# A change to a kernel

A Trainium2 kernel in Tile for eight cores. Each change is traced through the code before it is run; then its result is given, and at the end why.

## The inputs

From the reference program:

~~~python
D_MODEL = 1024
BATCH = 1
SEQ = 2048
DEPTH = 1
CHUNK = 64
QBLK = 128
MIX_WIDTH = D_MODEL
DIFF_QK_DIM = 64
DIFF_V_DIM = 2 * DIFF_QK_DIM
DIFF_HEADS = (MIX_WIDTH // 2) // DIFF_V_DIM
SB_DIM = 64
SB_HEADS = (MIX_WIDTH // 2) // SB_DIM
NUM_BUCKETS = 32
MAX_DISTANCE = 128
D_FF = ((8 * D_MODEL + 3 * 256 - 1) // (3 * 256)) * 256
EPS = 1e-6
DIFF_Q_COLS = DIFF_HEADS * 2 * DIFF_QK_DIM
DIFF_V_COLS = DIFF_HEADS * DIFF_V_DIM
SB_COLS = SB_HEADS * SB_DIM
IN_COLS = 2 * DIFF_Q_COLS + DIFF_V_COLS + 3 * SB_COLS
SPLIT_POINTS = (DIFF_Q_COLS, 2 * DIFF_Q_COLS, 2 * DIFF_Q_COLS + DIFF_V_COLS,
                2 * DIFF_Q_COLS + DIFF_V_COLS + SB_COLS,
                2 * DIFF_Q_COLS + DIFF_V_COLS + 2 * SB_COLS)
kernel_name = "hymba_diffattn_stickbreaking_block"
_drawn_inputs = setup_float32
def setup_float32(seed: int = 0) -> dict:
    key = jax.random.key(0)
    ks = jax.random.split(key, 20)
    f32 = jnp.float32
    def gain(k, shape):
        return 1.0 + 0.05 * jax.random.normal(k, shape, f32)
    return {
        "x": jax.random.normal(ks[0], (BATCH, SEQ, D_MODEL), f32),
        "norm1_w": gain(ks[1], (DEPTH, D_MODEL)),
        "w_in": jax.random.normal(ks[2], (DEPTH, D_MODEL, IN_COLS), f32) * D_MODEL ** -0.5,
        "q_norm_w": gain(ks[3], (DEPTH, DIFF_QK_DIM)),
        "k_norm_w": gain(ks[4], (DEPTH, DIFF_QK_DIM)),
        "lambda_q1": 0.1 * jax.random.normal(ks[5], (DEPTH, DIFF_QK_DIM), f32),
        "lambda_k1": 0.1 * jax.random.normal(ks[6], (DEPTH, DIFF_QK_DIM), f32),
        "lambda_q2": 0.1 * jax.random.normal(ks[7], (DEPTH, DIFF_QK_DIM), f32),
        "lambda_k2": 0.1 * jax.random.normal(ks[8], (DEPTH, DIFF_QK_DIM), f32),
        "diff_out_norm_w": gain(ks[9], (DEPTH, DIFF_V_DIM)),
        "sb_out_norm_w": gain(ks[10], (DEPTH, SB_DIM)),
        "w_out": jax.random.normal(ks[11], (DEPTH, MIX_WIDTH, D_MODEL), f32) * MIX_WIDTH ** -0.5,
        "norm2_w": gain(ks[12], (DEPTH, D_MODEL)),
        "w_gate": jax.random.normal(ks[13], (DEPTH, D_MODEL, D_FF), f32) * D_MODEL ** -0.5,
        "w_up": jax.random.normal(ks[14], (DEPTH, D_MODEL, D_FF), f32) * D_MODEL ** -0.5,
        "w_down": jax.random.normal(ks[15], (DEPTH, D_FF, D_MODEL), f32) * D_FF ** -0.5,
        "rel_bias": 0.5 * jax.random.normal(ks[16], (NUM_BUCKETS, DIFF_HEADS), f32),
    }
def setup_float32(seed=0):
    import zlib
    import numpy as np
    out = dict(_drawn_inputs(seed))
    spreads = {}
    factors = {'lambda_q1': 8.0, 'lambda_k2': 3.289}
    for name, (base, spread) in spreads.items():
        noise = np.random.default_rng([zlib.crc32(name.encode()), seed]).standard_normal(out[name].shape)
        drawn = base * np.exp(spread * noise) if base else spread * noise
        out[name] = __import__('jax').numpy.asarray(drawn.astype(out[name].dtype))
    for name, factor in factors.items():
        out[name] = (out[name] * factor).astype(out[name].dtype)
    return out
def setup_inputs():
    return {k: jnp.asarray(v).astype(jnp.bfloat16) for k, v in setup_float32(0).items()}
~~~

## The kernel

This version passes the check below. Parts that the changes do not touch are left out, as marked.

~~~python
import numpy as np
import concourse.bass as bass
import concourse.tile as tile
from concourse import mybir
from concourse.kernels.custom_comms.mesh import (
    tile_mesh_allgather_device,
    tile_mesh_alltoall_device,
)
AF = mybir.ActivationFunctionType
ALU = mybir.AluOpType
AX = mybir.AxisListType
BF = mybir.dt.bfloat16
F32 = mybir.dt.float32
GROUPS = [list(range(8))]
EPS = 1e-6
NEG = -30000.0
DEBUG = True
def input_shard_spec():
    return {"rel_bias": (None, ("core_a", "core_b"))}
def _bucket(rel):
    nb, max_exact, max_distance = 16, 8, 128
    ret = (rel > 0).astype(np.int64) * nb
    n = np.abs(rel)
    nf = np.maximum(n, 1).astype(np.float32)
    large = max_exact + (
        np.log(nf / np.float32(max_exact))
        / np.float32(np.log(max_distance / max_exact))
        * np.float32(nb - max_exact)
    ).astype(np.int64)
    large = np.minimum(large, nb - 1)
    return ret + np.where(n < max_exact, n, large)
def _constants():
    import ml_dtypes
    bf = ml_dtypes.bfloat16
    ident = np.eye(128, dtype=np.float32)
    rev = ident[:, ::-1]
    p = np.arange(128)
    k = 127 - np.arange(128)
    sbmask = np.where(k[None, :] >= p[:, None], NEG, 0.0)
    cst = np.concatenate([ident, rev, sbmask], axis=1).astype(bf)
    s = np.arange(384)
    onehot = (_bucket(127 - s)[None, :] == np.arange(32)[:, None]).astype(bf)
    comp = np.repeat((np.arange(8) % 2)[:, None], 128, axis=1).astype(np.float32)
    return cst, onehot, comp
class Plan:
    ENGINES = ("PE", "ACT", "DVE", "POOL", "SP", "NONE")
    def __init__(self, slots, t0=0.0):
        self.slots = {k: [t0] * n for k, n in slots.items()}
        self.tasks = []
        self.t0 = t0
        self.holders = {}
    def add(self, eng, cost, fn, deps=(), prio=0.0, acq=(), rel=(), lat=0.0, after=0.0):
        t = {
            "eng": eng, "cost": cost, "fn": fn, "deps": [d for d in deps if d is not None],
            "prio": (prio, len(self.tasks)), "acq": acq, "rel": rel, "lat": lat, "after": after,
            "end": None,
        }
        self.tasks.append(t)
        return t
    def run(self):
        free = {e: self.t0 for e in self.ENGINES}
        pending = list(self.tasks)
        users = {}
        for t in self.tasks:
# ... lines 65 to 68 left out
        while pending:
            best = None
            for e in self.ENGINES:
                cands = []
                for t in pending:
                    if t["eng"] != e or any(d["end"] is None for d in t["deps"]):
                        continue
                    r = max(free[e], t["after"])
                    for d in t["deps"]:
                        same = d["eng"] == e
                        gap = 0.0 if same and e == "PE" else (0.07 if same else 0.2)
                        r = max(r, d["end"] + d["lat"] + gap)
                    ok = True
                    for pool, _ in t["acq"]:
                        if not self.slots[pool]:
                            ok = False
                            break
                        r = max(r, min(self.slots[pool]))
                    if ok:
                        cands.append((r, t))
                if not cands:
                    continue
                te = min(c[0] for c in cands)
                near = [c for c in cands if c[0] <= te + 0.04]
                c = min(near, key=lambda c: c[1]["prio"])
                if best is None or c[0] < best[0]:
                    best = (c[0], c[1], e)
            if best is None:
                for t in pending[:400]:
                    if all(d["end"] is not None for d in t["deps"]):
                        print("STUCK", t["eng"], t["fn"].__qualname__[-60:], t["prio"], t["acq"])
                print("STUCK", self.slots)
            assert best is not None, "no schedulable task"
            start, t, e = best
            for pool, key in t["acq"]:
                s = self.slots[pool]
                s.remove(min(s))
            t["end"] = start + t["cost"]
            if e != "NONE":
                free[e] = t["end"]
            for r in t["rel"]:
                users[r] -= 1
                last[r] = max(last.get(r, 0.0), t["end"])
                if users[r] == 0:
                    self.slots[r[0]].append(last[r] + 0.2)
# ... lines 114 to 118 left out
    def report(self):
        import collections
        nb = int(max(t["end"] for t in self.order) / 10) + 1
        for e in self.ENGINES[:4]:
            h = [0.0] * nb
# ... lines 124 to 128 left out
        for t in self.order:
            n = t["fn"].__qualname__.split("kernel.<locals>.")[-1].split(".")[0] if t["fn"] else "gate"
            a = g.setdefault((n, t["prio"][0]), [1e9, 0])
            a[0] = min(a[0], t["end"] - t["cost"]); a[1] = max(a[1], t["end"])
        for k, v in g.items():
            print("PLAN", k, round(v[0], 1), round(v[1], 1))
def kernel(tc, ins, outs):
# ... lines 136 to 145 left out
    wvec_d = nc.dram_tensor("k_wvec", [1, 384], BF)
    from contextlib import ExitStack
    with ExitStack() as es:
        const = es.enter_context(tc.sbuf_pool(name="const", bufs=1))
        wpool = es.enter_context(tc.sbuf_pool(name="weights", bufs=1))
        pj_cm = tc.sbuf_pool(name="proj", bufs=1, side="right")
        pj = pj_cm.__enter__()
        attn_cm = tc.sbuf_pool(name="attn", bufs=1)
        work_cm = tc.sbuf_pool(name="work", bufs=3)
        small = es.enter_context(tc.sbuf_pool(name="small", bufs=4))
        attn = attn_cm.__enter__()
        work = work_cm.__enter__()
        ps_s = es.enter_context(tc.psum_pool(name="ps_s", bufs=4))
        ps_pd = es.enter_context(tc.psum_pool(name="ps_pd", bufs=1))
        ps_ps = es.enter_context(tc.psum_pool(name="ps_ps", bufs=1))
        ps_d = es.enter_context(tc.psum_pool(name="ps_d", bufs=2))
        xres = [const.tile([128, 1024], BF, name=f"x{h}") for h in range(2)]
        def load_x(h):
            nc.sync.dma_start(
                out=xres[h][:], in_=x[0, bass.ds(pid * 128 + h * 1024, 128), :]
            )
        ET = mybir.EngineType
        ENG = {ET.PE, ET.Activation, ET.DVE, ET.Pool, ET.SP}
# ... lines 169 to 171 left out
        mhalf = const.tile([128, 16], F32, name="mhalf")
        nc.vector.memset(mhalf[:], -0.5)
        warm = const.tile([128, 1], F32, name="warm")
        nc.scalar.activation(warm[:], mhalf[:, 0:1], AF.Tanh)
        cst = const.tile([128, 384], BF, name="cst")
        nc.scalar.dma_start(out=cst[:], in_=cst_d[:, :])
        ident, rev, sbmask = (cst[:, k * 128 : (k + 1) * 128] for k in range(3))
        w1t = pj.tile([128, 8], BF, name="w1t")
        nc.scalar.dma_start(out=w1t[:], in_=ins["norm1_w"][0, :].rearrange("(c p) -> p c", p=128))
        revf = pj.tile([128, 128], F32, name="revf")
        nc.scalar.dma_start(out=revf[:], in_=revf_d[:, :])
        win = pj.tile([128, 8, 448], BF, name="win")
        hd = pid // 2
# ... lines 185 to 192 left out
        ):
            nc.sync.dma_start(
                out=win[:, :, dst : dst + width], in_=wv[:, :, bass.ds(src, width)]
            )
        load_x(1)
        relb = const.tile([32, 1], BF, name="relb")
        nc.sync.dma_start(out=relb[:], in_=ins["rel_bias"][:, :])
        oneh = pj.tile([32, 384], BF, name="oneh")
        nc.sync.dma_start(out=oneh[:], in_=onehot_d[:, :])
        qkw = const.tile([64, 2], BF, name="qkw")
        nc.sync.dma_start(out=qkw[:, 0:1], in_=ins["q_norm_w"][0, :].unsqueeze(1))
        nc.sync.dma_start(out=qkw[:, 1:2], in_=ins["k_norm_w"][0, :].unsqueeze(1))
        lamv = const.tile([128, 4, 64], BF, name="lamv")
        for n, nm in enumerate(("lambda_q1", "lambda_k1", "lambda_q2", "lambda_k2")):
            nc.sync.dma_start(out=lamv[:, n, :], in_=ins[nm][0:1, :].to_broadcast([128, 64]))
        comp = const.tile([128, 1], F32, name="comp")
        nc.sync.dma_start(out=comp[:], in_=comp_d[bass.ds(pid, 1), :].rearrange("o p -> p o"))
        b15 = const.tile([128, 1], BF, name="b15")
        nc.sync.dma_start(out=b15[:], in_=ins["rel_bias"][15:16, :].to_broadcast([128, 1]))
        wsb = const.tile([128, 64], BF, name="wsb")
        nc.sync.dma_start(out=wsb[:], in_=ins["sb_out_norm_w"][0:1, :].to_broadcast([128, 64]))
        wdo = const.tile([128, 128], BF, name="wdo")
        nc.sync.dma_start(out=wdo[:], in_=ins["diff_out_norm_w"][0:1, :].to_broadcast([128, 128]))
        def scale_win(eng, dst, width):
            eng.tensor_tensor(
                out=win[:, :, dst : dst + width], in0=win[:, :, dst : dst + width],
                in1=w1t[:].unsqueeze(2).to_broadcast([128, 8, width]), op=ALU.mult,
            )
        qtd = attn.tile([128, 16, 128], BF, name="qtd")
        qts = attn.tile([128, 16, 128], BF, name="qts")
        ktd = attn.tile([128, 16, 128], BF, name="ktd")
        kt = attn.tile([128, 16, 128], BF, name="kt")
        vt = attn.tile([128, 16, 194], BF, name="vt")
        send = [attn.tile([128, 8, 192], BF, name=f"send{h}") for h in range(2)]
        NF = 3
        fac = [attn.tile([128, 514], F32, name=f"fac{n}") for n in range(NF)]
        nc.vector.memset(qtd[64:128, :, :], 0.0)
        nc.vector.memset(qts[0:64, :, :], 0.0)
        nc.gpsimd.memset(ktd[64:128, :, :], 1.0)
        nc.vector.memset(vt[:, :, 192:193], 1.0)
        for n in range(NF):
            nc.vector.memset(fac[n][:, 0:1], 1.0)
        ones1 = pj.tile([1, 1], F32, name="ones1")
        nc.vector.memset(ones1[:], 1.0)
        pieces = ((0, 0, 4), (0, 4, 8), (1, 0, 8))
        uT = [pj.tile([128, 8, (b - a) * 128], BF, name=f"uT{n}") for n, (h, a, b) in enumerate(pieces)]
        ssall = [pj.tile([1, 8, 128], F32, name=f"ssall{h}") for h in range(2)]
        rcol = const.tile([128, 16], F32, name="rcol")
        ecol = const.tile([128, 16], F32, name="ecol")
        with tc.collective(
            replica_groups=GROUPS, shared_outs=[t[:] for t in uT + ssall], sems=5
        ) as cc:
            def flip(half):
                pt = ps_s.tile([128, 8, 128], BF, name="s")
                for c in range(8):
                    nc.tensor.transpose(
                        pt[:, c, :], xres[half][:, c * 128 : (c + 1) * 128], rev
                    )
                return pt
            def cast(n, mine):
                cc.remote_dma_broadcast_einops(
                    uT[n][:], mine[:].rearrange("p c t -> p (c t)"),
                    remote_sem=cc.sems[n], repeat="R p f -> S p R f",
                )
            def square(half):
                sqj = pj.tile([128, 1024], BF, name="sqj")
                ss = small.tile([128, 1], F32, name="ss1")
                nc.scalar.activation(sqj[:], xres[half][:], AF.Square, accum_out=ss[:])
                return ss
            def row(half, ss):
                prow = ps_d.tile([128, 512], F32, name="pd")
                nc.tensor.matmul(prow[0:1, 0:128], lhsT=ss[:], rhs=revf[:], start=True, stop=True)
                srow = pj.tile([1, 128], F32, name="srow", bufs=2)
                nc.vector.tensor_copy(srow[:], prow[0:1, 0:128])
                cc.remote_dma_broadcast_einops(
                    ssall[half][:], srow[:], remote_sem=cc.sems[3 + half],
                    repeat="R p f -> S p R f",
                )
            mines = [
                pj.tile([128, c1 - c0, 128], BF, name=f"mine{n}")
                for n, (h, c0, c1) in enumerate(pieces)
            ]
            pt = flip(0)
            nc.vector.tensor_copy(mines[0][:], pt[:, 0:4, :])
            nc.scalar.copy(mines[1][:], pt[:, 4:8, :])
            cast(0, mines[0])
            cast(1, mines[1])
            scale_win(nc.vector, 0, 64)
            scale_win(nc.gpsimd, 64, 64)
            scale_win(nc.vector, 128, 64)
            ss = square(0)
            row(0, ss)
            scale_win(nc.gpsimd, 192, 64)
            scale_win(nc.vector, 256, 64)
            scale_win(nc.vector, 320, 128)
            pt = flip(1)
            nc.vector.tensor_copy(mines[2][:, 0:4, :], pt[:, 0:4, :])
            nc.scalar.copy(mines[2][:, 4:8, :], pt[:, 4:8, :])
            cast(2, mines[2])
            ss = square(1)
            row(1, ss)
            for n in range(3):
                cc.wait_inc(cc.sems[n], 16, acquire=[uT[n][:]])
            for half in range(2):
                cc.wait_inc(cc.sems[3 + half], 16, acquire=[ssall[half][:]])
        qkf = const.tile([64, 2], F32, name="qkf")
        wqk = const.tile([64, 1], F32, name="wqk")
        lprod = const.tile([128, 2, 64], F32, name="lprod")
        lsum = const.tile([128, 2], F32, name="lsum")
        lexp = const.tile([128, 2], F32, name="lexp")
        lam1 = const.tile([128, 1], F32, name="lam1")
        coef = const.tile([128, 1], F32, name="coef")
        wdf = const.tile([128, 128], F32, name="wdf")
        wrow = pj.tile([1, 384], BF, name="wrow")
        tb = const.tile([128, 256], BF, name="tb")
        b15f = const.tile([128, 1], F32, name="b15f")
        K = {}
        def k_wqk():
            nc.vector.tensor_copy(qkf[:], qkw[:])
            nc.vector.tensor_scalar(
                out=wqk[:], in0=qkf[:, 0:1], scalar1=qkf[:, 1:2], scalar2=0.125,
                op0=ALU.mult, op1=ALU.mult,
            )
        def k_lam():
            lv = lamv[:].rearrange("p (g t) d -> p g t d", t=2)
            nc.vector.tensor_mul(lprod[:], lv[:, :, 0, :], lv[:, :, 1, :])
            nc.vector.tensor_reduce(out=lsum[:], in_=lprod[:], axis=AX.X, op=ALU.add)
        def k_exp():
            nc.scalar.activation(lexp[:], lsum[:], AF.Exp)
        def k_coef():
            nc.vector.tensor_scalar(
                out=lam1[:], in0=lexp[:, 0:1], scalar1=lexp[:, 1:2], scalar2=1.0 + (0.8 - 0.6),
                op0=ALU.subtract, op1=ALU.add,
            )
            nc.vector.tensor_scalar(
                out=coef[:], in0=lam1[:], scalar1=comp[:], scalar2=-1.0,
                op0=ALU.mult, op1=ALU.mult,
            )
            nc.vector.tensor_scalar(
                out=coef[:], in0=coef[:], scalar1=1.0, scalar2=None, op0=ALU.add
            )
            nc.vector.tensor_scalar(
                out=wdf[:], in0=wdo[:], scalar1=1.0 - (0.8 - 0.6), scalar2=None, op0=ALU.mult
            )
            nc.vector.tensor_copy(b15f[:], b15[:])
        def k_bias():
            K["pw"] = ps_s.tile([128, 512], F32, name="s")
            nc.tensor.matmul(
                K["pw"][0:1, 0:384], lhsT=relb[:], rhs=oneh[:], start=True, stop=True
            )
        def k_row():
            nc.vector.tensor_copy(wrow[:], K["pw"][0:1, 0:384])
        def k_hankel():
            nc.sync.dma_start(out=wvec_d[:, :], in_=wrow[:])
            wap = wvec_d[:, :]
            hank = bass.AP(tensor=wap.tensor, offset=wap.offset, ap=[[1, 128], [1, 256]])
            nc.sync.dma_start(out=tb[:], in_=hank)
        def k_mask():
            nc.vector.memset(tb[0:64, 0:64], NEG)
        RS = {}
        def row_sums(half):
            pc = RS[half] = ps_s.tile([128, 512], F32, name="s")
            for m in range(8):
                nc.tensor.matmul(
                    pc[:, m : m + 1],
                    lhsT=ssall[half][0:1, m, :],
                    rhs=ones1[:], start=True, stop=True,
                )
        def row_ms(half):
            sl = slice(half * 8, half * 8 + 8)
            pc = RS[half]
            ms = RS[half, "m"] = small.tile([128, 8], F32, name="ms_x")
            nc.vector.tensor_scalar(
                out=ms[:], in0=pc[:, 0:8], scalar1=1.0 / 1024, scalar2=EPS,
                op0=ALU.mult, op1=ALU.add,
            )
            nc.vector.tensor_scalar(
                out=ecol[:, sl], in0=ms[:], scalar1=EPS, scalar2=None, op0=ALU.mult
            )
        def row_pow(half):
            sl = slice(half * 8, half * 8 + 8)
            nc.gpsimd.tensor_tensor(
                out=rcol[:, sl], in0=RS[half, "m"][:], in1=mhalf[:, 0:8], op=ALU.pow
            )
        wg = wpool.tile([128, 8, 2816], BF, name="wg")
        wu = wpool.tile([128, 8, 2816], BF, name="wu")
        landed = const.tile([128, 1], BF, name="landed")
        def k_mark():
            K["mark"] = nc.gpsimd.tensor_copy(landed[:], uT[2][:, 7, 1023:1024])
        def k_weights():
            wgv = ins["w_gate"][0].rearrange("(c p) f -> p c f", p=128)
            wuv = ins["w_up"][0].rearrange("(c p) f -> p c f", p=128)
            for q in range(4):
                sl = slice(q * 704, (q + 1) * 704)
                for dst, src in ((wg, wgv), (wu, wuv)):
                    dma = nc.sync.dma_start(out=dst[:, :, sl], in_=src[:, :, sl])
                    tc.add_manual_dep(
                        dma.ins, K["mark"].ins.name,
                        mybir.DependencyInfo(
                            mybir.DependencyClass.Sync, mybir.DependencyReason.DATA
                        ),
                        reason="bulk weights after the gather",
                    )
        head.__exit__(None, None, None)
        pl = Plan(
            {"s": 4, "po": 1, "pv": 1, "pd": 2, "fac": NF, "pb": 3, "a": 3, "at": 3, "e": 3,
             "qkn": 3, "tt": 2, "o": 2, "obd": 2},
            t0=0.0,
        )
        add = pl.add
        def pe(n):
            return n / 1950.0
        def act(n, extra=0.0):
            return n / 1200.0 + 0.06 + extra
        def rms(ss_task, ss, n, width, tag, prio, box, key, eps=EPS):
            def ms():
                t = small.tile([128, width], F32, name="ms_" + tag)
                nc.vector.tensor_scalar(
                    out=t[:], in0=box[ss][:], scalar1=1.0 / n, scalar2=eps,
                    op0=ALU.mult, op1=ALU.add,
                )
                box[key + "m"] = t
            def pw():
                r = small.tile([128, width], F32, name="rs_" + tag)
                nc.gpsimd.tensor_tensor(
                    out=r[:], in0=box[key + "m"][:], in1=mhalf[:, 0:width], op=ALU.pow
                )
                box[key] = r
            a = add("DVE", 0.07, ms, [ss_task], prio)
            return add("POOL", 0.6, pw, [a], prio)
        kready, qready, vready, dready, pj_last = {}, {}, {}, {}, []
        def project(b, prio):
            half, blk = divmod(b, 8)
            if half == 0:
                uv = [uT[c // 4][:, blk, (c % 4) * 128 : (c % 4) * 128 + 128] for c in range(8)]
            else:
                uv = [uT[2][:, blk, c * 128 : c * 128 + 128] for c in range(8)]
            B = {}
            pool, tag = (ps_s, "s") if b in (2, 3) else (ps_d, "pd")
            key = (tag, f"proj{b}")
            def mm(c0):
                def f():
                    if c0 == 0:
                        B["pp"] = pool.tile([128, 512], F32, name=tag)
                    for c in range(c0, c0 + 2):
                        nc.tensor.matmul(
                            B["pp"][:, 0:448], lhsT=uv[c], rhs=win[:, c, :],
                            start=(c == 0), stop=(c == 7),
                        )
                return f
            m = None
            for c0 in (0, 2, 4, 6):
                m = add("PE", pe(896), mm(c0), [m], -2.5 if b < 4 and c0 < 4 else prio,
                        acq=[key] if c0 == 0 else (),
                        after=9.0 if half else (3.0 if c0 > 2 else 0.0))
            def qk():
                return B["pp"][:, 0:256].rearrange("p (g e d) -> p g e d", g=2, e=2)
            def f_sq():
                B["sq"] = small.tile([128, 2, 64], F32, name="sqqk", bufs=2)
                nc.scalar.activation(B["sq"][:], qk()[:, :, 0, :], AF.Square)
            def f_ss():
                B["ss"] = small.tile([128, 2], F32, name="ssqk")
                nc.vector.tensor_reduce(out=B["ss"][:], in_=B["sq"][:], axis=AX.X, op=ALU.add)
            def f_cp():
                B["qkn"] = work.tile([128, 2, 2, 64], BF, name="qkn")
                nc.scalar.activation(
                    B["qkn"][:, :, 1, :], qk()[:, :, 1, :], AF.Copy, scale=rcol[:, b : b + 1]
                )
            def f_v():
                nc.scalar.activation(
                    vt[:, b, 0:192], B["pp"][:, 256:448], AF.Copy, scale=rcol[:, b : b + 1]
                )
            def f_qkn():
                nc.vector.tensor_tensor(
                    out=B["qkn"][:, :, 0, :], in0=qk()[:, :, 0, :],
                    in1=B["r"][:].unsqueeze(2).to_broadcast([128, 2, 64]), op=ALU.mult,
                )
            sq = add("ACT", 0.16, f_sq, [m], prio)
            cp = add("ACT", 0.25, f_cp, [m, rs_task[b // 8]], prio, acq=[("qkn", b)], rel=[key])
            ss = add("DVE", 0.2, f_ss, [sq], prio)
            vready[b] = add("ACT", 0.31, f_v, [m, rs_task[b // 8]], prio, rel=[key])
            r = rms(ss, "ss", 64, 2, "qk", prio, B, "r", ecol[:, b : b + 1])
            qn = add("DVE", 0.2, f_qkn, [r, cp], prio, rel=[key])
            ks = ("s", f"pt{b}")
            def f_t():
                B["pt"] = ps_s.tile([128, 8, 128], BF, name="s")
                nc.tensor.transpose(B["pt"][:, 0, :], B["qkn"][:, 0].rearrange("p e d -> p (e d)"), rev)
                nc.tensor.transpose(B["pt"][:, 1, :], B["qkn"][:, 1].rearrange("p e d -> p (e d)"), ident)
            tr = add("PE", 0.22, f_t, [qn], prio, acq=[ks], rel=[("qkn", b)])
            def f_qd():
                nc.vector.tensor_scalar(
                    out=qtd[0:64, b, :], in0=B["pt"][0:64, 0, :], scalar1=wqk[:], scalar2=None,
                    op0=ALU.mult,
                )
            def f_qs():
                nc.scalar.copy(qts[64:128, b, :], B["pt"][64:128, 0, :])
            def f_k():
                nc.scalar.copy(kt[:, 15 - b, :], B["pt"][:, 1, :])
            def f_kd():
                nc.gpsimd.tensor_copy(ktd[0:64, 15 - b, :], kt[0:64, 15 - b, :])
            qd = add("DVE", 0.19, f_qd, [tr, k1], prio, rel=[ks])
            qs = add("ACT", 0.16, f_qs, [tr], prio, rel=[ks])
            k = add("ACT", 0.16, f_k, [tr], prio, rel=[ks])
            kd = add("POOL", 0.2, f_kd, [k], prio)
            qready[b], kready[b], dready[b] = qs, k, [qd, kd]
            pj_last.append(tr)
        nfac, chain = [0], {}
        sent = {}
        def stick(i, prio):
            half, blk = divmod(i, 8)
            n = i + 1
            B = {}
            prev_scan, prev_key, prev_pv = None, None, None
            for c0 in range(0, n, 4):
                cw = min(4, n - c0)
                prev_scan, prev_key, prev_pv = stick_chunk(
                    i, n, c0, cw, prio, B, prev_scan, prev_key, prev_pv
                )
            def f_sq():
                B["sqo"] = small.tile([128, 64], F32, name="sqo", bufs=2)
                B["sso"] = small.tile([128, 1], F32, name="sso")
                nc.scalar.activation(B["sqo"][:], B["po"][:], AF.Square, accum_out=B["sso"][:])
            def f_cp():
                B["ob"] = small.tile([128, 64], F32, name="ob", bufs=2)
                nc.scalar.copy(B["ob"][:], B["po"][:])
            def f_send():
                nc.vector.scalar_tensor_tensor(
                    out=send[half][:, blk, 128:192], in0=B["ob"][:], scalar=B["r"][:],
                    in1=wsb[:], op0=ALU.mult, op1=ALU.mult,
                )
            sq = add("ACT", 0.2, f_sq, [prev_pv], -3.0, rel=[("po", i)])
            cp = add("ACT", 0.11, f_cp, [prev_pv], -3.0, rel=[("po", i)])
            r = rms(sq, "sso", 64, 1, "so", prio, B, "r")
            sent["s", i] = add("DVE", 0.15, f_send, [r, cp], prio)
        def stick_chunk(i, n, c0, cw, prio, B, prev_scan, prev_key, prev_pv):
            w = cw * 128
            kb = 15 - i + c0
            C = {}
# ... lines 531 to 537 left out
            def f_z():
                z = C["z"] = ps_s.tile([128, 512], F32, name="s")
# ... lines 540 to 554 left out
            def f_th():
                nc.scalar.activation(fb[:, 1 : 1 + w], C["z"][:, 0:w], AF.Tanh, scale=-0.0625)
            def f_f():
                nc.gpsimd.tensor_scalar(
                    out=fb[:, 1 : 1 + w], in0=fb[:, 1 : 1 + w], scalar1=0.5, scalar2=0.5,
                    op0=ALU.mult, op1=ALU.add,
                )
            def f_scan():
                pb = work.tile([128, 514], F32, name="pb")
                init = 1.0 if first else B["pb"][:, 512:513]
                nc.vector.tensor_tensor_scan(
                    out=pb[:, 0 : 1 + w], data0=fb[:, 0 : 1 + w], data1=fb[:, 0 : 1 + w],
                    initial=init, op0=ALU.mult, op1=ALU.bypass,
                )
                B["pb"] = C["pb"] = pb
            def f_sub():
                a = C["a"] = work.tile([128, 512], BF, name="a")
                pb = C["pb"]
                nc.vector.tensor_tensor(
                    out=a[:, 0:w], in0=pb[:, 0:w], in1=pb[:, 1 : 1 + w], op=ALU.subtract
                )
            def f_t():
                pt = C["pt"] = ps_s.tile([128, 8, 128], BF, name="s")
                for t in range(cw):
                    nc.tensor.transpose(pt[:, t, :], C["a"][:, t * 128 : (t + 1) * 128], ident)
            def f_at():
                C["at"] = work.tile([128, 4, 128], BF, name="at")
                nc.scalar.copy(C["at"][:, 0:cw, :], C["pt"][:, 0:cw, :])
            def f_pv():
                if first:
                    B["po"] = ps_ps.tile([128, 64], F32, name="po")
                for t in range(cw):
                    j = i - c0 - t
                    nc.tensor.matmul(
                        B["po"][:], lhsT=C["at"][:, t, :], rhs=vt[:, j, 0:64],
                        start=(first and t == 0), stop=(lastc and t == cw - 1),
                    )
# ... lines 592 to 608 left out
        def diff(i, prio, gate):
            half, blk = divmod(i, 8)
            n = i + 1
            B = {}
            chunks = [[i, i - 1] if i else [i]]
            far = list(range(i - 2, -1, -1))
            chunks += [far[m : m + 4] for m in range(0, len(far), 4)]
            done, pv = 0, None
            for ci, blks in enumerate(chunks):
                pv = diff_chunk(i, n, ci, blks, done, B, prio, pv, gate)
                done += len(blks)
            def f_ob():
                B["ob"] = small.tile([128, 129], F32, name="obd", bufs=2)
                nc.scalar.copy(B["ob"][:], B["pv"][:])
            def f_rl():
                rl = B["rl"] = small.tile([128, 1], F32, name="rl")
                nc.vector.reciprocal(rl[:], B["ob"][:, 128:129])
            def f_send():
                nc.vector.tensor_scalar(
                    out=send[half][:, blk, 0:128], in0=B["ob"][:, 0:128], scalar1=B["rl"][:],
                    scalar2=coef[:], op0=ALU.mult, op1=ALU.mult,
                )
            t = add("ACT", 0.17, f_ob, [pv], -3.0, rel=[("pv", i)], acq=[("obd", i)])
            t = add("DVE", 0.08, f_rl, [t], -3.0)
            sent["d", i] = add("DVE", 0.2, f_send, [t], -3.0, rel=[("obd", i)])
        def diff_chunk(i, n, ci, blks, done, B, prio, prev_pv, gate):
            w = len(blks) * 128
            C = {}
            sk, ek = ("s", f"l{i}_{ci}"), ("e", f"e{i}_{ci}")
            def f_l():
                s = C["s"] = ps_s.tile([128, 512], F32, name="s")
                if ci == 0:
                    nc.tensor.matmul(s[:, 0:w], lhsT=ident, rhs=tb[:, 0:w], start=True, stop=False)
                for t, j in enumerate(blks):
                    nc.tensor.matmul(
                        s[:, t * 128 : (t + 1) * 128], lhsT=ktd[:, 15 - j, :], rhs=qtd[:, i, :],
                        start=(ci > 0), stop=(ci > 0 or t == len(blks) - 1),
                    )
            def f_e():
                e = C["e"] = work.tile([128, 4, 128], BF, name="e")
                ev = e[:].rearrange("p a b -> p (a b)")
                if ci == 0:
                    nc.scalar.activation(ev[:, 0:w], C["s"][:, 0:w], AF.Exp)
                else:
                    nc.scalar.activation(ev[:, 0:w], C["s"][:, 0:w], AF.Exp, bias=b15f[:])
            def f_pv():
                if ci == 0:
                    B["pv"] = ps_pd.tile([128, 129], F32, name="pv")
                for t, j in enumerate(blks):
                    nc.tensor.matmul(
                        B["pv"][:], lhsT=C["e"][:, t, :], rhs=vt[:, j, 64:193],
                        start=(done + t == 0), stop=(done + t == n - 1),
                    )
# ... lines 662 to 670 left out
        L = {}
        h1, hT, u2, htask, hdone = [None] * 2, [None] * 2, [None] * 2, [None] * 2, [[], []]
        def mix(half, prio, arrive):
            B = {}
            def f_yd():
                rv = recv[half]
                yd = B["yd"] = wdp.tile([128, 4, 128], F32, name="yd")
                rr = rv[:, :, 0:128].rearrange("p (h c) d -> p h c d", c=2)
                nc.vector.tensor_add(yd[:], rr[:, :, 0, :], rr[:, :, 1, :])
            def f_sq():
                B["ss"] = small.tile([128, 4], F32, name="yss")
                for h in range(4):
                    sq = small.tile([128, 128], BF, name="ysq", bufs=2)
                    nc.scalar.activation(
                        sq[:], B["yd"][:, h, :], AF.Square, accum_out=B["ss"][:, h : h + 1]
                    )
            def f_msb():
                B["mx"] = wdp.tile([128, 1024], BF, name="mix")
                nc.gpsimd.tensor_copy(
                    B["mx"][:, 512:1024].rearrange("p (r d) -> p r d", r=8),
                    recv[half][:, :, 128:192],
                )
            def f_mh(h):
                def f():
                    nc.vector.scalar_tensor_tensor(
                        out=B["mx"][:, h * 128 : (h + 1) * 128], in0=B["yd"][:, h, :],
                        scalar=B["r"][:, h : h + 1], in1=wdf[:], op0=ALU.mult, op1=ALU.mult,
                    )
                return f
# ... lines 700 to 704 left out
            def f_t(src, key):
                def f():
                    B[key] = ps_d.tile([128, 8, 128], BF, name="pd")
                    for c in range(8):
                        nc.tensor.transpose(
                            B[key][:, c, :], B[src][:, c * 128 : (c + 1) * 128], ident
                        )
                return f
            def f_ev(key, dst, name):
                def f():
                    B[dst] = wdp.tile([128, 8, 128], BF, name=name, bufs=2 if name == "u2" else 1)
                    nc.vector.tensor_copy(B[dst][:], B[key][:])
                return f
# ... lines 718 to 721 left out
            def f_mm(d, c0):
                def f():
                    if c0 == 0:
                        B["pp", d] = ps_d.tile([128, 512], F32, name="pd")
                    for c in range(c0, c0 + 2):
                        nc.tensor.matmul(
                            B["pp", d][:], lhsT=B["mixT"][:, c, :],
                            rhs=L["wo"][:, c, d * 512 : (d + 1) * 512],
                            start=(c == 0), stop=(c == 7),
                        )
                return f
            def f_h(d):
                def f():
                    if d == 0:
                        h1[half] = wdp.tile([128, 1024], F32, name=f"h{half}")
                    nc.vector.tensor_add(
                        h1[half][:, d * 512 : (d + 1) * 512], B["pp", d][:],
                        xres[half][:, d * 512 : (d + 1) * 512],
                    )
                return f
            for d in range(2):
                kd = ("pd", f"wo{half}{d}")
                m = None
                for c0 in (0, 2, 4, 6):
                    m = add("PE", pe(1024), f_mm(d, c0), [ev, m, L["wo_task"]], prio,
                            acq=[kd] if c0 == 0 else ())
                hd_.append(add("DVE", 0.6, f_h(d), [m] + hd_, prio, rel=[kd]))
            def f_sq2():
                B["u"] = wdp.tile([128, 1024], BF, name="mix")
                B["ss2"] = small.tile([128, 1], F32, name="ss1")
                nc.scalar.activation(B["u"][:], h1[half][:], AF.Square, accum_out=B["ss2"][:])
            def f_u():
                nc.vector.scalar_tensor_tensor(
                    out=B["u"][:], in0=h1[half][:], scalar=B["r2"][:], in1=L["w2b"][:],
                    op0=ALU.mult, op1=ALU.mult,
                )
            s2 = add("ACT", 1.03, f_sq2, hd_, prio)
            r2 = rms(s2, "ss2", 1024, 1, "n1", prio, B, "r2")
            uu = add("DVE", 1.2, f_u, [r2], prio)
            k2 = ("pd", f"ut{half}")
            tr2 = add("PE", 0.84, f_t("u", "pt2"), [uu], prio, acq=[k2])
            def f_u2():
                f_ev("pt2", "u2T", "u2")()
                u2[half] = B["u2T"]
                hT[half] = wdp.tile([128, 22, 128], BF, name=f"hT{half}")
            htask[half] = add("DVE", 0.6, f_u2, [tr2], prio, rel=[k2])
        def gateup(half, fg, prio):
            B = {}
            kp = ("pd", f"gu{half}_{fg}")
            def f_mm(q):
                k, t = (0, 0, 2, 2)[q], q % 2
                wt = wg if k == 0 else wu
                def f():
                    if q == 0:
                        B["pp"] = ps_d.tile([128, 4, 128], F32, name="pd")
                    fi = fg * 2 + t
                    for c in range(8):
                        nc.tensor.matmul(
                            B["pp"][:, k + t, :], lhsT=wt[:, c, fi * 128 : (fi + 1) * 128],
                            rhs=u2[half][:, c, :], start=(c == 0), stop=(c == 7),
                        )
                return f
            m = [None]
            for q in range(4):
                m.append(add("PE", pe(1024), f_mm(q), [htask[half], m[-1]], prio,
                             acq=[kp] if q == 0 else ()))
            def f_tt():
                B["tt"] = wdp.tile([128, 2, 128], F32, name="tt", bufs=2)
                nc.scalar.activation(B["tt"][:], B["pp"][:, 0:2, :], AF.Tanh, scale=0.5)
            def f_gg():
                B["gg"] = B["tt"]
                nc.vector.scalar_tensor_tensor(
                    out=B["gg"][:], in0=B["tt"][:], scalar=1.0, in1=B["pp"][:, 0:2, :],
                    op0=ALU.add, op1=ALU.mult,
                )
            def f_h():
                nc.vector.tensor_mul(
                    hT[half][:, fg * 2 : fg * 2 + 2, :], B["gg"][:], B["pp"][:, 2:4, :]
                )
            tt = add("ACT", act(256), f_tt, [m[4]], prio, acq=[("tt", (half, fg))])
            gg = add("DVE", 0.34, f_gg, [tt], prio, )
            hdone[half].append(
                add("DVE", 0.34, f_h, [gg], prio, rel=[("tt", (half, fg)), kp])
            )
        def down(half, d, prio):
            B = {}
            sl = slice(d * 512, (d + 1) * 512)
            ka = ("pd", f"dn{half}_{d}")
            def f_mm(f0):
                def g():
                    if f0 == 0:
                        B["acc"] = ps_d.tile([128, 512], F32, name="pd")
                    for f in (f0, f0 + 1):
                        nc.tensor.matmul(
                            B["acc"][:], lhsT=hT[half][:, f, :], rhs=L["wd"][f // 2][:, f % 2, sl],
                            start=(f == 0), stop=(f == 21),
                        )
                return g
            def f_o():
                o = B["o"] = wdp.tile([128, 512], BF, name="o", bufs=2)
                nc.vector.scalar_tensor_tensor(
                    out=o[:], in0=B["acc"][:], scalar=0.5, in1=h1[half][:, sl],
                    op0=ALU.mult, op1=ALU.add,
                )
            def f_g():
                if "eb" not in L:
                    L["eb"] = wpool.tile([128, 4, 8, 512], BF, name="wg")
                ev = L["eb"][:, half * 2 + d]
                tile_mesh_allgather_device(
                    tc, ev, B["o"][:], "R p f -> S p R f", replica_groups=GROUPS
                )
            def f_s():
                nc.sync.dma_start(
                    out=out[0, half * 1024 : (half + 1) * 1024, sl].rearrange(
                        "(r p) d -> p r d", p=128
                    ),
                    in_=L["eb"][:, half * 2 + d],
                )
            m = None
            for f0 in range(0, 22, 2):
                m = add("PE", pe(1024), f_mm(f0), [m, L["wd_task"]] + hdone[half], prio,
                        acq=[ka] if f0 == 0 else ())
            ok = ("o", (half, d))
            o = add("DVE", 0.62, f_o, [m], prio, acq=[ok], rel=[ka])
            g = add("POOL", 1.0, f_g, [o] + hdone[1], prio, lat=5.0, rel=[ok])
            add("SP", 0.1, f_s, [g], prio)
        k1 = add("DVE", 0.2, k_wqk, (), -2.6, after=2.5)
        k2 = add("DVE", 0.4, k_lam, (), 2.0, after=5.0)
        k3 = add("ACT", 0.1, k_exp, [k2], 2.0)
        k4 = add("DVE", 0.5, k_coef, [k3], 2.0)
        k5 = add("PE", 0.3, k_bias, (), -2.6, acq=[("s", "bias")], after=2.5)
        k6 = add("DVE", 0.47, k_row, [k5], -2.6, rel=[("s", "bias")])
        k7 = add("SP", 3.0, k_hankel, [k6], -2.6, lat=3.0)
        k8 = add("DVE", 0.1, k_mask, [k7], 2.0)
        k9 = add("POOL", 0.1, k_mark, (), -2.6, after=10.0)
        add("SP", 1.0, k_weights, [k9, k7], -2.6)
        rs_task = []
        for h in range(2):
            kr = ("s", f"rs{h}")
            t = add("PE", 0.6, lambda h=h: row_sums(h), (), 4.0 * h - 2.0, acq=[kr], after=2.0 + 6 * h)
            t = add("DVE", 0.2, lambda h=h: row_ms(h), [t], -2.0, rel=[kr])
            rs_task.append(add("POOL", 0.7, lambda h=h: row_pow(h), [t], -2.0))
        for b in range(16):
            project(b, 0.65 * b - 1.5)
        for i in range(16):
            stick(i, float(i))
        gate = add("NONE", 0.0, None, [k8, k4] + [d for b in range(16) for d in dready[b]])
        for i in range(16):
            diff(i, 5.0 + 0.1 * i if i < 8 else 13.0 + 0.3 * (i - 8), gate)
        def f_late():
            pj_cm.__exit__(None, None, None)
            nonlocal wdp
            wdp = es.enter_context(
                tc.sbuf_pool(name="late", bufs=1, side="right", reuse_waits="tile")
            )
            recv.extend(wdp.tile([128, 8, 192], BF, name=f"recv{h}") for h in range(2))
            L["w2b"] = wdp.tile([128, 1024], BF, name="w2b")
            nc.sync.dma_start(
                out=L["w2b"][:], in_=ins["norm2_w"][0:1, :].to_broadcast([128, 1024])
            )
            L["wo"] = wdp.tile([128, 8, 1024], BF, name="wo")
            nc.sync.dma_start(
                out=L["wo"][:], in_=ins["w_out"][0].rearrange("(c p) d -> p c d", p=128)
            )
        wdp, recv = None, []
        L["wo_task"] = add("SP", 0.2, f_late, pj_last, -10.0, lat=10.0)
        def f_a2a(half):
            def f():
                tile_mesh_alltoall_device(tc, recv[half][:], send[half][:], replica_groups=GROUPS)
            return f
        arrive = []
        for half in range(2):
            deps = [sent[k, i] for k in "sd" for i in range(half * 8, half * 8 + 8)]
            arrive.append(
                add("POOL", 1.0, f_a2a(half), deps + [L["wo_task"]], -5.0, lat=4.0)
            )
        def f_fin():
            work_cm.__exit__(None, None, None)
            attn_cm.__exit__(None, None, None)
            fin = es.enter_context(tc.sbuf_pool(name="fin", bufs=1, reuse_waits="tile"))
            L["wd"] = []
            for f in range(11):
                t = fin.tile([128, 2, 1024], BF, name=f"wd{f}")
                nc.sync.dma_start(
                    out=t[:],
                    in_=ins["w_down"][0, f * 256 : (f + 1) * 256, :].rearrange(
# ... lines 908 to 918 left out
        for half in range(2):
            for d in range(2):
                down(half, d, 90.0 + half * 2 + d)
        with tc.manual_schedule(engines=ENG):
            pl.run()
        if DEBUG:
            pl.report()
~~~

## The check

Each version is built for the chip and then run in the instruction-level simulator with its race detector on. The run must end, and the outputs must be finite and agree with the reference within bounds. A version can fail by a data race, a semaphore race, a deadlock, NaN or inf, wrong values, a read of memory that it has not written, or a refusal by the build. The simulator fills memory that was never written with NaN and refuses most reads of bytes that still belong to an earlier tile. Tile gives a tile its slot at its first write; tiles of one tag take their slots in the order in which the code first writes them, while other ready work may be reordered; a deadlock over slots is found when the kernel is built. The race detector takes semaphore waits and drains, with what follows from them, as order. Queue order serves between TensorE's matmuls and transposes, except in the row-tile case below; on another engine it does not order a compute instruction's write after an earlier compute instruction's read, whatever the distance. It also counts as data races, when nothing orders them, two engines on one PSUM bank and 32-partition quadrant, reads included; two matmuls from different row tiles of one tiling mode into one bank and quadrant; and two Pool instructions in which different Q7 cores both read or both write the same 16 partitions, the cores being counted from each operand's start partition. A wait on an engine's compute instruction covers its earlier compute instructions. Most reads of SBUF or PSUM bytes last written under another tensor's name are refused, padding included.

## Change 1, to the kernel above

~~~diff
--- before.py
+++ after.py
@@ -14,6 +14,7 @@
 GROUPS = [list(range(8))]
 EPS = 1e-6
 NEG = -30000.0
+LOGIT_SAFE = 60.0
 DEBUG = True
 def input_shard_spec():
     return {"rel_bias": (None, ("core_a", "core_b"))}
@@ -255,9 +256,9 @@
                     remote_sem=cc.sems[n], repeat="R p f -> S p R f",
                 )
             def square(half):
-                sqj = pj.tile([128, 1024], BF, name="sqj")
+                sqj = kt[:, 8 * half : 8 * half + 8, :].rearrange("p a b -> p (a b)")
                 ss = small.tile([128, 1], F32, name="ss1")
-                nc.scalar.activation(sqj[:], xres[half][:], AF.Square, accum_out=ss[:])
+                nc.scalar.activation(sqj, xres[half][:], AF.Square, accum_out=ss[:])
                 return ss
             def row(half, ss):
                 prow = ps_d.tile([128, 512], F32, name="pd")
@@ -349,6 +350,83 @@
             nc.sync.dma_start(out=tb[:], in_=hank)
         def k_mask():
             nc.vector.memset(tb[0:64, 0:64], NEG)
+        bnd = const.tile([1, 4], F32, name="bnd")
+        flag = const.tile([1, 1], mybir.dt.int32, name="flag")
+        def k_bound_t():
+            K["wt"] = ps_s.tile([128, 512], F32, name="s")
+            nc.tensor.matmul(
+                K["wt"][0:1, 0:64], lhsT=wqk[:], rhs=revf[0:64, 64:128], start=True, stop=True
+            )
+        def k_bound():
+            nc.vector.tensor_reduce(
+                out=bnd[:, 0:1], in_=K["wt"][0:1, 0:64], axis=AX.X, op=ALU.max,
+                apply_absolute_value=True,
+            )
+            nc.vector.tensor_reduce(
+                out=bnd[:, 1:2], in_=wrow[:], axis=AX.X, op=ALU.max, apply_absolute_value=True
+            )
+            nc.vector.tensor_scalar(
+                out=bnd[:, 2:3], in0=bnd[:, 0:1], scalar1=65.0, scalar2=bnd[:, 1:2],
+                op0=ALU.mult, op1=ALU.add,
+            )
+            nc.vector.tensor_scalar(
+                out=bnd[:, 3:4], in0=bnd[:, 2:3], scalar1=LOGIT_SAFE, scalar2=None, op0=ALU.is_le
+            )
+            nc.vector.tensor_scalar(
+                out=flag[:], in0=bnd[:, 3:4], scalar1=-1.0, scalar2=1.0, op0=ALU.mult, op1=ALU.add
+            )
+        def row_max():
+            top = work.tile([128, 16], F32, name="top", bufs=1)
+            for i in range(16):
+                cand = small.tile([128, 5], F32, name="cand")
+                far = list(range(i - 2, -1, -1))
+                chunks = [[i, i - 1] if i else [i]]
+                chunks += [far[m : m + 4] for m in range(0, len(far), 4)]
+                for ci, blks in enumerate(chunks):
+                    w = len(blks) * 128
+                    s = ps_s.tile([128, 512], F32, name="s")
+                    if ci == 0:
+                        nc.tensor.matmul(
+                            s[:, 0:w], lhsT=ident, rhs=tb[:, 0:w], start=True, stop=False
+                        )
+                    k0 = 15 - blks[0]
+                    nc.tensor.matmul(
+                        s[:, 0:w], lhsT=qtd[:, i, :], rhs=ktd[:, k0 : k0 + len(blks), :],
+                        start=(ci > 0), stop=True,
+                    )
+                    nc.vector.tensor_reduce(
+                        out=cand[:, ci : ci + 1], in_=s[:, 0:w], axis=AX.X, op=ALU.max
+                    )
+                    if ci:
+                        nc.vector.tensor_scalar(
+                            out=cand[:, ci : ci + 1], in0=cand[:, ci : ci + 1], scalar1=b15f[:],
+                            scalar2=None, op0=ALU.add,
+                        )
+                nc.vector.tensor_reduce(
+                    out=top[:, i : i + 1], in_=cand[:, 0 : len(chunks)], axis=AX.X, op=ALU.max
+                )
+            neg = work.tile([128, 2, 16], BF, name="neg", bufs=1)
+            nc.vector.tensor_scalar(
+                out=neg[:, 0, :], in0=top[:], scalar1=-1.0, scalar2=None, op0=ALU.mult
+            )
+            rest = work.tile([128, 16], F32, name="rest", bufs=1)
+            nc.vector.tensor_add(rest[:], top[:], neg[:, 0, :])
+            nc.vector.tensor_scalar(
+                out=neg[:, 1, :], in0=rest[:], scalar1=-1.0, scalar2=None, op0=ALU.mult
+            )
+            pt = ps_s.tile([128, 8, 128], BF, name="s")
+            nc.tensor.transpose(pt[0:32, 0, :], neg[:].rearrange("p g i -> p (g i)"), ident)
+            rows = work.tile([32, 128], BF, name="rows", bufs=1)
+            nc.vector.tensor_copy(rows[:], pt[0:32, 0, :])
+            for g in range(2):
+                nc.sync.dma_start(
+                    out=qtd[64 + g : 65 + g, :, :],
+                    in_=rows[g * 16 : g * 16 + 16, :].unsqueeze(0),
+                )
+        def guard():
+            unsafe = nc.values_load(flag[0:1, 0:1], min_val=0, max_val=1)
+            with tc.If(unsafe > 0, preferred_fallthrough_block=False):
+                row_max()
         RS = {}
         def row_sums(half):
             pc = RS[half] = ps_s.tile([128, 512], F32, name="s")
@@ -865,7 +943,9 @@
             project(b, 0.65 * b - 1.5)
         for i in range(16):
             stick(i, float(i))
-        gate = add("NONE", 0.0, None, [k8, k4] + [d for b in range(16) for d in dready[b]])
+        kb = add("PE", 0.1, k_bound_t, [k1], 2.0, acq=[("s", "bound")], after=6.0)
+        kb = add("DVE", 0.9, k_bound, [kb, k6], 2.0, rel=[("s", "bound")])
+        gate = add("NONE", 0.0, guard, [k8, k4, kb] + [d for b in range(16) for d in dready[b]])
         for i in range(16):
             diff(i, 5.0 + 0.1 * i if i < 8 else 13.0 + 0.3 * (i - 8), gate)
         def f_late():
~~~

### Trace

1. The diff in order.
 - `LOGIT_SAFE = 60.0` is a new constant.
 - `square` now writes its junk output to `kt[:, 8*half:8*half+8, :]` in place of the `pj` tile `sqj` (2048 bytes per partition).
 - `bnd` [1,4] F32 and `flag` [1,1] int32 are added to `const`.
 - `k_bound_t` is a matmul into a `ps_s` tile of tag "s", reading `wqk` and `revf`.
 - `k_bound` is five DVE instructions over that PSUM row, `wrow`, `bnd` and `flag`.
 - `row_max` adds tags `top`, `neg`, `rest`, `rows` (`work`, bufs=1) and `cand` (`small`, bufs=4), takes many "s" tiles, and sends two DMAs into `qtd[64:66]`.
 - `guard` loads `flag` and wraps `row_max` in `tc.If`.
 - The plan gains two `kb` tasks, and `gate` now runs `guard`.

2. `square`. Is the view legal? `kt` is [128,16,128] BF; half 0 takes blocks 0..7 and half 1 blocks 8..15, each 8·128 = 1024 contiguous elements, matching `xres[half]` [128,1024]. Does the junk reach a reader? Block 15-b is rewritten by `nc.scalar.copy(kt[:, 15 - b, :], B["pt"][:, 1, :])` for b = 0..15, so every block is replaced. `f_kd` and the stick tasks follow `kready`, which is that copy. Write-after-write is ACT to ACT on one tracked tile and under one name, so Tile records it. `ss` still comes from `accum_out`, in F32. Closed.

3. `k_bound_t`. Shapes: lhsT `wqk` is [64,1] F32, rhs `revf[0:64, 64:128]` is [64,64] F32, out [1,64] F32. Is the constant slice the right one? `revf` is used as the reversed identity in `row`; row p has its one at column 127-p, so rows 0..63 hit columns 127..64. The result is `wqk` reversed, which leaves its maximum unchanged. `wqk` is written by `k_wqk`, the dependency `k1`. One bank, `start=True`.

4. Could `revf` or `wrow` be gone? Both live in `pj`, closed in `f_late`, whose deps are `pj_last`, sixteen projection transposes. The `kb` tasks carry priority 2.0 and are ready from 6.0. Projection 15 has priority 0.65·15 − 1.5 = 8.25 and cannot begin before 9.0. `f_late` is therefore planned well after them unless slot "s" starves the PE task; priority 2.0 wins over later projections and sticks when a slot is free. Closed by these numbers, though not by a dependency.

5. `k_bound`. First reduce: one PSUM input, F32 out. Second: `wrow` BF, written by `k_row`, and `k6` is a dependency. Then bnd2 = 65·bnd0 + bnd1, with an immediate and a pointer scalar, the same mix as in `k_coef`. `is_le` gives 1 or 0, and −1·x + 1 gives 0 when safe. All are DVE instructions on partition 0. The same-engine read-after-write hazard of a [P,1] scalar, which the Trainium skill says needs a semaphore, is on tracked tiles, so Tile emits the wait. `bnd[:, 0:4]` is written column by column before each read.

6. Which branch runs? Gains are 1 + 0.05·normal; a product of about 1.3 times 0.125 gives 0.17, times 65 gives about 11. `rel_bias` is 0.5·normal, at most about 2. The sum near 13 is far below 60, so `flag` = 0 and the body is skipped. Only its build, scheduling and tracking count. Numerically the diff path then sees zero rows in `qtd[64:128]`, as before.

7. Body operands, since they must still build. For i = 0: `blks` = [0], `k0` = 15, one block, w = 128. For i = 7: [7,6], then [5,4,3,2] with `k0` = 10, then [1,0] with `k0` = 14; `ktd[:, k0:k0+len]` is in range. For i = 15: five chunks, fitting `cand` [128,5]; the last is [1,0]. Widths are at most 512 F32, one bank. The transpose takes `neg` [128,32] BF to `pt[0:32,0,:]` BF, legal. `top` columns 0..15 are all written before `neg`.

8. The DMA source `rows[g * 16 : g * 16 + 16, :].unsqueeze(0)` is [1,16,128], so a non-leading dim steps partitions. The Trainium skill's DMA page warns that such an SBUF pattern builds and runs but mis-addresses, because the partition comes from dim 0. Would it fail here? It would be a real fault on the taken branch, but step 6 shows that branch is not taken. A refusal by the builder is possible, since neuron-cc rejects certain plain transposed forms; this is not that form. It stays a small risk.

9. Slots. `row_max` takes 2·1 + 4·2 + 4·3 + 4·4 + 2·5 = 48 "s" tiles plus `pt`, while the plan charges `gate` no slot. Could tiles opened before the guard and read after it hold all four? Stick z tiles go from `f_z` to `f_th` and the `pt` tiles from `f_t` to `f_at`; some may straddle the guard. Slots come from the free pool, so one free slot is enough, because each body tile is released by its reader inside the body. Four straddling tiles would be a deadlock found at build. The acquire lists of `stick_chunk` are left out, so the count at that instant cannot be formed. This stays open and is the main risk.

10. Ordering across the branch. The DMA into `qtd` precedes the diff matmuls as a tracked write; skipping needs the semaphores balanced by `tc.If`, which Tile owns. The `qtd`/`ktd` producers in the plan are in `dready`, the memsets of partitions 64 to 127 stand earlier in the code, and `b15f` and `tb` are in `k4` and `k8`, so nothing in the body reads unwritten bytes. `kb` being reused as a name in `kernel` is harmless: `stick_chunk` assigns its own local.

11. Space. Growth is `bnd` + `flag` 64, `cand` 128, `top`/`neg`/`rest` 192 and `rows` 256 bytes, about 640 bytes, against 2048 removed from `pj`. The limiting total is not formed here, and the growth is small.

12. Weighing. No certain fault was found on the executed path. The ranked possibilities are a slot deadlock at build from "s" tiles straddling `tc.If` (step 9), then a refusal of the odd DMA pattern (step 8). The riskiest new access on the executed path is the junk write into `kt`, closed by the later `f_k` copies. The forecast is a pass, with real doubt about the slots.

Verdict before the run: it passes the check (chance of passing: 64 in 100).

### Result

The version deadlocked.

~~~text
concourse.bass_interp.DeadlockException: Deadlock detected!
Tile s_1260 (needed by I-1257, BassTileConditionalBlock from kernel.py::428) is waiting for a slot of tag 's' (without tag= or offset=, a tile's tag is its name) of pool 'ps_s' (bufs=4); only 1 of that tag's slots is held (by s_1236), but this control-flow block can't start until as many are free as its body uses.
If the tiles on a line above must be live at the same time, raise bufs= for their tag or give some of them another tag.
Core 0, ins I-1495, InstTensorCopy from kernel.py::595 deadlocked waiting for instruction I-1257, BassTileConditionalBlock from kernel.py::428 to start in instruction I-1495
Core 0, ins I-1497, InstMatmult from kernel.py::719 deadlocked waiting for instruction I-1489, InstMatmult from kernel.py::418 to start in instruction I-1497
Core 0, ins I-1497, InstMatmult from kernel.py::719 deadlocked waiting for instruction I-1257, BassTileConditionalBlock from kernel.py::428 to start in instruction I-1497
Core 0, ins I-1498, InstMatmult from kernel.py::721 deadlocked waiting for instruction I-1492, InstDMACopy from kernel.py::422 to complete in instruction I-1498
Core 0, ins I-1498, InstMatmult from kernel.py::721 deadlocked waiting for instruction I-1493, InstDMACopy from kernel.py::422 to complete in instruction I-1498
Core 0, ins I-1498, InstMatmult from kernel.py::721 deadlocked waiting for instruction I-1497, InstMatmult from kernel.py::719 to start in instruction I-1498
Core 0, ins I-1498, InstMatmult from kernel.py::721 deadlocked waiting for instruction I-1489, InstMatmult from kernel.py::418 to start in instruction I-1498
Core 0, ins I-1500, InstMatmult from kernel.py::719 deadlocked waiting for instruction I-1497, InstMatmult from kernel.py::719 to start in instruction I-1500
Core 0, ins I-1500, InstMatmult from kernel.py::719 deadlocked waiting for instruction I-1498, InstMatmult from kernel.py::721 to start in instruction I-1500
[cut]
~~~

## Trying a fix

The message says the block from line 428, the `tc.If` in `guard`, cannot start: tag "s" has 4 slots, one is held by `s_1236`, and the block needs as many free as its body uses. `row_max` opens an "s" tile per chunk, 2·1 + 4·2 + 4·3 + 4·4 + 2·5 = 48, and then `pt`: 49 tiles that rotate through all 4 slots, against 3 free. `s_1236` was taken before the block; its release evidently lies behind it, though the message is cut. Step 9 was wrong that one free slot is enough. The line at fault is `s = ps_s.tile(...)` inside the chunk loop. The body must use at most 3 slots. The four PSUM pools' 4 + 1 + 1 + 2 tiles already fill 8 banks, so reuse within the body is the cure, not a larger `bufs`.

~~~diff
--- before.py
+++ after.py
@@ -378,4 +378,5 @@
         def row_max():
             top = work.tile([128, 16], F32, name="top", bufs=1)
+            s = ps_s.tile([128, 512], F32, name="s")
             for i in range(16):
                 cand = small.tile([128, 5], F32, name="cand")
@@ -385,5 +386,4 @@
                 for ci, blks in enumerate(chunks):
                     w = len(blks) * 128
-                    s = ps_s.tile([128, 512], F32, name="s")
                     if ci == 0:
                         nc.tensor.matmul(
~~~

The body now opens two "s" tiles, `s` and `pt`, so it needs at most two free slots and three are free. Each chunk's first matmul starts afresh and waits for the previous reduce of the same tile, a tracked dependency. No space is added. The remaining risks are a second and a third straddling tile together that the new order exposes, the unusual DMA source in the body, and a memory total that was not formed. A pass is likely. Chance of passing: 76 in 100.

The patched version was refused by the build.

~~~text
ValueError: I-1445: neuron-cc cannot compile the DMA traced at kernel.py:422. Its source access pattern on rows_1443 is [[1, 1], [128, 16], [1, 128]] ([step, count] in elements, after Bass reshaped it to match the other side), starting at element 0. Dim 0 has a step of 1, but dim 0 on SB visits partitions, which are 128 elements apart in this tensor. To stay inside one partition, make that partition dim 0 with a count of 1 and put the steps in later dims, for example tile[p : p + 1, :].rearrange("o (a b) -> o a b", b=...). To visit several partitions, step a multiple of 128 elements, or issue one DMA for each step of dim 0.
~~~

### A second try, on top of the first

The slot deadlock no longer shows; the build now refuses the copy that step 8 doubted. At line 422 `rows[g * 16 : g * 16 + 16, :].unsqueeze(0)` puts a size-1 dim before the partitions. The message prints the source as [[1, 1], [128, 16], [1, 128]]: dim 0 has a count of 1 and a step of 1, where a partition step of `rows` is 128 elements, and the 16 rows stand in dim 1. Each g wants sixteen source partitions, 16·g to 16·g + 15, gathered into the one partition 64 + g of `qtd`, in blocks 0 to 15. No single partition dim describes both sides. One repair is to name one partition on each side, which the message offers as one DMA per step. The other printed DMAs do not unsqueeze an SBUF slice of several partitions.

~~~diff
--- before.py
+++ after.py
@@ -420,8 +420,9 @@
             nc.vector.tensor_copy(rows[:], pt[0:32, 0, :])
             for g in range(2):
-                nc.sync.dma_start(
-                    out=qtd[64 + g : 65 + g, :, :],
-                    in_=rows[g * 16 : g * 16 + 16, :].unsqueeze(0),
-                )
+                for i in range(16):
+                    nc.sync.dma_start(
+                        out=qtd[64 + g : 65 + g, i, :],
+                        in_=rows[g * 16 + i : g * 16 + i + 1, :],
+                    )
         def guard():
             unsafe = nc.values_load(flag[0:1, 0:1], min_val=0, max_val=1)
~~~

Both sides of each copy are now [1, 128], one partition with a contiguous run, and the 32 copies write disjoint rows and blocks: row 16·g + i reaches block i of partition 64 + g, the place that `diff_chunk` reads for query block i. The two-tile body stays. New risks are the 32 DMAs inside the branch, whose completions later matmuls must await, and a fault further on that the refusal hid. No tile grows, and a pass is likely. Chance of passing: 77 in 100.

The patched version passed the check.

The run confirms that two "s" tiles let the block start and that one-partition copies build; the patched version was not run on a chip. The patch cures both faults for the check. It gives up rotation over "s" slots in the body, so each chunk waits for the previous reduce. By step 6 the branch is skipped, so its values are not proven. `gate` still acquires no slots in the plan.

## Why change 1 failed

The message gives the first rule: a control-flow block starts only when as many slots of a tag are free as the tiles opened in its body use. Before the change `gate` ran no function, so straddling tiles met no block. The second rule is in the build's refusal and the Trainium skill's DMA page: the SBUF side of a DMA takes its partitions from dim 0 alone, and a size-1 dim put in front hides the partition dim.

On a chip. The build stops while the instructions are being ordered, so no program exists and nothing reaches a chip.

The trace in hindsight. Step 9 found the right pool and the right count and then set the wrong threshold, "one free slot is enough". That assumed that the body's tiles are taken one at a time. An `If` is scheduled as one unit and needs the slots free at its start, and an outside reader cannot free a slot midway.

The printed code showed the exposure: `gate` has no `acq`, while `f_t` and `f_at`, or `f_z` and `f_th`, are separate functions with a tile live between them. Step 12 ranked this first, but the forecast was still a pass.

Step 8's suspect was the second fault, hidden by the deadlock. The step weighed it by whether the branch is taken and called a refusal a small risk, since the pattern is not the plain transposed form. The build refuses an access pattern in a branch that is never taken as readily as in one that is.

To carry over. When a conditional block is put into a planned schedule, count the slots of each tag that the tiles opened in its body use and check that the tiles of that tag live across the block's start leave that many free. Judge every access pattern in the body as if the branch were taken, because the build does.
